# A change to a kernel

A Trainium2 kernel in raw Bass. Each change is traced through the code before it is run; then its result is given, and at the end why.

## The inputs

From the reference program:

~~~python
D_MODEL = 1024
BATCH = 1
SEQ = 512
DEPTH = 1
MIX_WIDTH = D_MODEL
CONV_WIDTH = MIX_WIDTH // 2
CONV_GROUPS = 8
CONV_K = 3
HGRN_WIDTH = MIX_WIDTH - CONV_WIDTH
HGRN_HEAD_DIM = 128
HGRN_HEADS = HGRN_WIDTH // HGRN_HEAD_DIM
CHUNK = 64
IN_COLS = 3 * CONV_WIDTH + 4 * HGRN_WIDTH
N_MEM = 256
MEM_HEADS = 4
MEM_HEAD_DIM = D_MODEL // MEM_HEADS
PEER_HEADS = 8
PEER_N_KEYS = 128
PEER_N_EXPERTS = PEER_N_KEYS * PEER_N_KEYS
PEER_DK = 128
PEER_TOPK = 16
PEER_BLOCK = 128
EPS = 1e-6
kernel_name = "hymba_conv_hgrn2_memxattn_peer"
_drawn_inputs = setup_inputs
def setup_inputs(seed: int = 0) -> dict:
    key = jax.random.key(seed)
    ks = jax.random.split(key, 24)
    f32 = jnp.float32
    L, D = DEPTH, D_MODEL
    def nrm(k, shape, scale):
        return jax.random.normal(k, shape, f32) * scale
    def gain(k, shape):
        return 1.0 + 0.02 * jax.random.normal(k, shape, f32)
    return {
        "x": jax.random.normal(ks[0], (BATCH, SEQ, D), f32),
        "mem": jax.random.normal(ks[1], (BATCH, N_MEM, D), f32),
        "mix_norm_w": gain(ks[2], (L, D)),
        "w_in": nrm(ks[3], (L, D, IN_COLS), D ** -0.5),
        "conv_w": nrm(ks[4], (L, CONV_K, CONV_WIDTH), CONV_K ** -0.5),
        "conv_norm_w": gain(ks[5], (L, CONV_WIDTH)),
        "hgrn_lb_logits": 0.1 * jax.random.normal(ks[6], (L + 1, HGRN_WIDTH), f32),
        "hgrn_norm_w": gain(ks[7], (L, HGRN_WIDTH)),
        "w_out": nrm(ks[8], (L, MIX_WIDTH, D), MIX_WIDTH ** -0.5),
        "xattn_norm_w": gain(ks[9], (L, D)),
        "mem_norm_w": gain(ks[10], (L, D)),
        "wq_mem": nrm(ks[11], (L, D, D), D ** -0.5),
        "wkv_mem": nrm(ks[12], (L, D, 2 * D), D ** -0.5),
        "wo_mem": nrm(ks[13], (L, D, D), D ** -0.5),
        "ffn_norm_w": gain(ks[14], (L, D)),
        "peer_w_query": nrm(ks[15], (L, D, PEER_HEADS * 2 * PEER_DK), D ** -0.5),
        "peer_sub_keys": nrm(ks[16], (L, PEER_HEADS, 2, PEER_N_KEYS, PEER_DK), PEER_DK ** -0.5),
        "peer_down": nrm(ks[17], (L, PEER_N_EXPERTS, D), D ** -0.5),
        "peer_up": nrm(ks[18], (L, PEER_N_EXPERTS, D), 0.5),
        "final_norm_w": gain(ks[19], (D,)),
    }
def setup_inputs(seed=0):
    import zlib
    import numpy as np
    out = dict(_drawn_inputs(seed))
    spreads = {}
    factors = {'hgrn_lb_logits': 4.178,
     'hgrn_norm_w': 3.102,
     'xattn_norm_w': 6.272,
     'mem_norm_w': 5.1,
     'final_norm_w': 8.062,
     'ffn_norm_w': 7.712}
    for name, (base, spread) in spreads.items():
        noise = np.random.default_rng([zlib.crc32(name.encode()), seed]).standard_normal(out[name].shape)
        drawn = base * np.exp(spread * noise) if base else spread * noise
        out[name] = __import__('jax').numpy.asarray(drawn.astype(out[name].dtype))
    for name, factor in factors.items():
        out[name] = (out[name] * factor).astype(out[name].dtype)
    return out
~~~

## The kernel

This version passes the check below. Parts that the changes do not touch are left out, as marked.

~~~python
from contextlib import ExitStack
import concourse.bass as bass
from concourse import mybir
F32 = mybir.dt.float32
F32R = mybir.dt.float32r
BF16 = mybir.dt.bfloat16
U32 = mybir.dt.uint32
ALU = mybir.AluOpType
ACT = mybir.ActivationFunctionType
AX_X = mybir.AxisListType.X
P = 128
D = 1024
KC = D // P
SEQ = 512
NT = SEQ // P
# ... lines 16 to 25 left out
NK = 128
# ... lines 27 to 29 left out
RING = 4
FRONT = 84
RAW0, RAW = 68, 8
QPOS = RAW0 + RAW
USED = FRONT + RAW
ST = NT - 1
DT = NT - 1
# ... lines 37 to 43 stand in the diff
STEPS = DN // TB
HOTS = 3
PER_GROUP = 6
GROUPS = STEPS // PER_GROUP
DURING = AHEAD + PER_GROUP * GROUPS
DCH = DN // CH
FAR = DCH - 1
GT = 4
# ... lines 52 to 73 stand in the diff
FIRST_GATHER = 0
KEEP = 16
SPILL = NK - KEEP
def row_stream():
    stream, own, edge = [], 0, 0
    for k in range(ROWS):
        if edge < EDGE_SLOTS and k >= FIRST_EDGE:
            stream.append((True, edge))
# ... lines 82 to 90 left out
def build(nc, x_in, mem_in, vecs_in, final_in, ffn_in, front_w, keys_in, down_in, down_rows, up_in, out, gate_dram, hid_dram):
    ctx = ExitStack()
    with ctx:
        def sem(name):
            return ctx.enter_context(nc.semaphore(name))
        KB = 256
        with ExitStack() as over:
# ... lines 98 to 101 left out
            w_low = aliased("w_low", 28, [RING, D], 0)
            w_hi = aliased("w_high", 44, [RING, D], 44)
            hT_half = [aliased("hT_high", 60, [KC, SEQ], 60), aliased("hT_low", 76, [KC, SEQ], 76)]
# ... lines 105 to 120 left out
        kept = ctx.enter_context(nc.sbuf_tensor("kept", [P, 44 * KB], F32))
        under_w = ctx.enter_context(nc.sbuf_tensor("under_w", [P, 16 * KB], F32))
        arena = ctx.enter_context(nc.sbuf_tensor("arena", [P, int(147.5 * KB)], F32))
        psum = ctx.enter_context(nc.psum_tensor("psum", [P, 8, 512], F32))
        def at(kb, n, *dims):
            where, kb = (kept, kb) if kb < 44 else (under_w, kb - 44) if kb < 60 else (arena, kb - 60)
            a = where[:, int(kb * KB):int(kb * KB) + n]
            if len(dims) == 2:
                return a.rearrange("p (a b) -> p a b", a=dims[0])
            if len(dims) == 3:
                return a.rearrange("p (a b c) -> p a b c", a=dims[0], b=dims[1])
            return a
# ... lines 133 to 148 left out
        ring = at(28, RING * D, RING, D)
        hn = at(92, NT * D, NT, D)
# ... lines 151 to 183 left out
                self.hk = at(small + 6, rows * P, rows, P)
        dense_k, sparse_k = TopK(108, 124, 5), TopK(184, 92, 2)
        hk = dense_k.hk
        esum = at(27.75, 16)
# ... lines 188 to 200 stand in the diff
        fin_out = at(60, NT * D, NT, D)
        iota2 = psum[:, 3, 0:P].bitcast(BF16).rearrange("p (j r) -> p j r", r=2)
        gate_ps = psum[:, 3, P:P + 3 * P // 2]
        pieces = gate_ps.bitcast(BF16).rearrange("p (n q r) -> p n q r", q=3, r=2)
# ... lines 205 to 212 left out
        hid_ones = [at(156, 10 * DN, 10, DN), at(133, 3 * DN, 3, DN)] + [at(kb, DN, 1, DN) for kb in (114, 205.5, 138)]
        hid_kept = [at(kb, DN) for kb in [156 + 1.5 * j for j in range(10)] + [133, 134.5, 136, 114, 205.5, 138]]
        uraw = at(76, RING_U * D, RING_U, D)
        wraw = at(108, 4 * DN, 4, DN)
        gates = [at(kb, FAR * GT * CH, FAR, GT * CH) for kb in (116, 45, 50, 55)]
        hidr = at(60, 4 * DN, 4, DN)
        ld_mem, ld_vec, ld_fin, ld_last = (sem(n) for n in ("ld_mem", "ld_vec", "ld_fin", "ld_keys_and_ffn"))
        ld_x = [sem(f"ld_x{t}") for t in range(NT)]
# ... lines 221 to 227 stand in the diff
        ld_c = [sem(f"ld_up_rows{j}") for j in range(RING_C)]
        dot_done, gel3_ready, sparse_added = sem("dot_done"), sem("gel3_ready"), sem("sparse_added")
        up_high, up_low = sem("up_high"), sem("up_low")
        consts = sem("consts")
        class Norm:
            def __init__(self, name, src, dst, hT, tiles, gain, col, banks):
                self.src, self.dst, self.hT, self.tiles, self.gain, self.col, self.banks = src, dst, hT, tiles, gain, col, banks
                self.root, self.h, self.tr, self.high, self.ready = (
                    sem(f"{name}_{s}") for s in ("root", "h", "transposed", "high", "ready"))
# ... lines 237 to 245 left out
        bank_free = sem("bank_free")
        i_out, k_out, v_out = sem("i_out"), sem("k_out"), sem("v_out")
        rows_done = sem("i_and_v_done")
        lb_step = sem("lower_bound_step")
        fg_ready, logf_ready, G_ready, expG_ready, qk_ready = (
            sem(n) for n in ("fg_ready", "logf_ready", "G_ready", "expG_ready", "qk_ready"))
        conv_y, conv_sq, conv_sum, conv_root = (sem(n) for n in ("conv_y", "conv_sq", "conv_sum", "conv_root"))
        ke_tr, ke_out, a_done, a_ready = (sem(n) for n in ("ke_tr", "ke_out", "a_done", "a_ready"))
        u_done, s_ready, o_done, o_sq, o_sum, o_root = (
            sem(n) for n in ("u_done", "s_ready", "o_done", "o_sq", "o_sum", "o_root"))
        product_done, x_added_to = sem("output_product_done"), sem("x_mixed_then_attended")
        MIXED, MIX_PRODUCTS = 2 * NT, NT + 1
        q_out, sc_done, sc_max, sc_exp, p_ready, p_tr, pT_out, ao_done, ao_out = (
            sem(n) for n in ("q_out", "sc_done", "sc_max", "sc_exp", "p_ready", "p_tr", "pT_out", "ao_done", "ao_out"))
        qp_high, kv_high, kv_low = (sem(n) for n in ("q_then_p_high", "k_and_v_high", "k_and_v_low"))
        qp_out, pk_done, pk_out = sem("qp_out"), sem("pk_done"), sem("pk_out")
        KS = 4
        qs_out = sem("qs_out")
        best_ready, e_ready, hk_ready, hk_tr, hkT_out = (
            sem(n) for n in ("best_ready", "e_ready", "hk_ready", "hk_tr", "hkT_out"))
        hot_ready, gate_done, gate_out = (sem(n) for n in ("hot_ready", "gate_done", "gate_out"))
        stored = [sem(f"gates_stored{s}") for s in range(2)]
        ld_up = [sem(f"ld_up{s}") for s in range(RING_U)]
        ld_gate = [sem(f"ld_gate{s}") for s in range(4)]
        ld_hid = [sem(f"ld_hid{s}") for s in range(4)]
        hid_stored = [sem(f"hid_stored{s}") for s in range(2)]
        gelu_out, w_raw, w_high, w_ready, up_done, out_done, x_added = (
            sem(n) for n in ("gelu_out", "w_raw", "w_high", "w_ready", "up_done", "out_done", "x_added"))
        ao_high, y_high, y_ready = sem("ao_high"), sem("y_high"), sem("y_ready")
        fin_root, fin_y, out_stored = (sem(n) for n in ("fin_root", "fin_y", "out_stored"))
        edge_moved, edge_ones = sem("edge_moved"), sem("edge_ones")
        dve_step, act_step, pool_step = sem("dve_step"), sem("act_step"), sem("pool_step")
        class Steps:
            def __init__(self, eng, own):
                self.eng, self.own, self.n = eng, own, 0
            def put(self, ins):
                ins.then_inc(self.own, 1)
                self.n += 1
            def end(self):
                self.eng.wait_ge(self.own, self.n)
# ... lines 286 to 291 stand in the diff
        def kv_part(n):
            if n < 4:
                return [a[:, 2 * n:2 * n + 2, :] for a in (KT_half[0], KT, KT_half[1])]
# ... lines 295 to 297 left out
        def _(sp):
            def load_block(b, s):
                sp.dma_start(ring[:, s, :], front_w[bass.ds(b, 1)].rearrange("b p n -> (b p) n")).then_inc(wt[s], 16)
            def load_down(i, s):
                sp.dma_start(ring[:, s, :], down_in[bass.ds(i, 1)].rearrange("b p n -> (b p) n")).then_inc(wt[s], 16)
# ... lines 303 to 320 left out
            def load_up(i, s):
                sp.dma_start(uraw[:, up_slot(s), :], up_in[bass.ds(i, 1)].rearrange("b p n -> (b p) n")).then_inc(ld_up[s], 16)
            def load_gates(i, s):
                sp.dma_start(gates[s], gate_dram[:, :, bass.ds(i * CH, GT * CH)]).then_inc(ld_gate[s], 16)
            def load_hid(i, s):
                sp.dma_start(hidr[:, s, 0:DE], hid_dram[bass.ds(i, 1)].rearrange("b p n -> (b p) n")).then_inc(ld_hid[s], 16)
# ... lines 327 to 382 left out
        def _(pool):
# ... lines 384 to 398 left out
            def low(b, s):
                pool.wait_ge(high_ready, b + 1)
                nc.gpsimd.tensor_tensor(w_low[:, s, :], ring[:, s, :], w_hi[:, s, :].bitcast(F32),
                                        ALU.subtract).then_inc(low_ready, 1)
            nc.gpsimd.memset(aT, 0.0).then_inc(consts, 1)
            def kv_low_part(n):
                pool.wait_ge(kv_high, n + 1)
                high, raw, lo = kv_part(n)
                nc.gpsimd.tensor_tensor(lo, raw, high.bitcast(F32), ALU.subtract).then_inc(kv_low, 1)
# ... lines 408 to 410 left out
            for b in range(40, 56):
                low(b, b % 4)
                if b < 46:
                    kv_low_part(b - 40)
                elif b >= 54:
                    kv_low_part(b - 54 + 6)
            with pool.Fori(14, FRONT // 4) as r:
# ... lines 418 to 435 stand in the diff
                if i == FIRST_GATHER:
                    pool.wait_ge(idx_ready, 1)
                    while k < 5:
                        down_row(k)
                        k += 1
                if i == FIRST_GATHER + 1:
                    while k < RING_A:
                        if k == 5:
                            pool.wait_ge(pk_done, KS + 4 * DT)
                        down_row(k)
                        k += 1
                while k < DOTS_A and i > FIRST_GATHER and (k - RING_A) * (AHEAD - 8 - FIRST_GATHER) < (i - FIRST_GATHER - 1) * (DOTS_A - RING_A):
                    down_row(k)
                    k += 1
            pool.wait_ge(hk_ready, DT - 1)
            pool.wait_ge(hk_tr, DT - 1)
            while k < DOTS_A + RING_B:
# ... lines 453 to 463 stand in the diff
                if k < RING:
                    pool.wait_ge(block_used, USED + NK - RING + k + 1)
                elif k == RING:
                    pool.wait_ge(block_used, USED + NK)
                if RING <= k < RING_C:
                    pool.wait_ge(up_done, k - RING + 1)
                if RING + 2 <= k < RING_C:
                    pool.wait_ge(w_raw, 2 * (3 if k == RING + 2 else 6))
                if k >= RING_C:
                    pool.wait_ge(sparse_added, k - RING_C + 1)
# ... lines 474 to 479 stand in the diff
            act.sem_inc(bank_free, 4)
            act.sem_inc(gelu_out, 2)
            act.sem_inc(gate_out, 3)
            step = Steps(act, act_step)
            def square(u, t):
                step.end()
                step.put(nc.scalar.activation(junk, u.src[:, t, :], ACT.Square, accum_out=ss[:, u.col + t:u.col + t + 1]))
# ... lines 487 to 491 left out
            def norm_tiles(u, landed, count):
                for t in range(u.tiles):
                    act.wait_ge(landed[t], count[t])
# ... lines 495 to 502 left out
            def high(b, s, landed):
                act.wait_ge(wt[s], landed)
                nc.scalar.activation(w_hi[:, s, :], ring[:, s, :], ACT.Copy).then_inc(high_ready, 1)
            def high_up(i, s, landed):
                act.wait_ge(ld_up[s], landed)
                nc.scalar.activation(up_hi[:, s % 4, :], uraw[:, up_slot(s), :], ACT.Copy).then_inc(up_high, 1)
            def weight_high(i, s):
                act.wait_ge(w_raw, i * 2 + 2)
                nc.scalar.activation(wgt_half[0][:, s, :], wraw[:, s, :], ACT.Copy).then_inc(w_high, 1)
            def ahead(b):
# ... lines 513 to 604 left out
            def kv_high_part(n):
# ... lines 606 to 609 left out
                high, raw, _ = kv_part(n)
# ... lines 611 to 632 left out
            def attention_exp(h):
# ... lines 634 to 636 left out
                for t in range(NT):
                    bank = 2 * ((h + 1) % 2) + t // 2
# ... lines 639 to 684 left out
            def query_out(n):
# ... lines 686 to 688 left out
                j, bank = (n + RAW) % 16, 4 + n % 4
# ... lines 690 to 716 left out
            def early(i, s, landed, used, slot_free, done, first=False):
# ... lines 718 to 723 left out
                nc.scalar.activation(hid[s % 2], psum[:, 4 + s % 2, 0:DE], ACT.Gelu).then_inc(gelu_out, 1)
# ... lines 725 to 727 left out
            def early_at(i):
                early(i, i % 4, 16 * ((USED + i + 2) // 4 + 1), USED + i + 1, 16 * (i // 2) if i > 1 else None, i + 3, i == 0)
            def early_tiles(i0, i1):
                with act.Fori(i0 // 4, i1 // 4) as r:
                    for s in range(4):
                        early(r * 4 + s, s, r * 16 + 16 * ((USED + s + 2) // 4 + 1), r * 4 + (USED + s + 1),
# ... lines 734 to 743 stand in the diff
                    .then_inc(hkT_out, 1)
# ... lines 745 to 762 stand in the diff
                    turned_out(CHOSEN[1])
            for i in range(EXP_AT[-1], AHEAD - 1):
                early_at(i)
            act.wait_ge(hk_tr, 2)
            turned_out(CHOSEN[2])
            early_at(AHEAD - 1)
            def store_gates(c, q):
                rows = P // PIECES
                act.dma_start(gate_dram[:, c, q * rows * CH:(q + 1) * rows * CH],
                              stage[:, c % 2, q * rows:(q + 1) * rows, :].rearrange("p i n -> p (i n)"))\
                    .then_inc(stored[c % 2], 16)
            for n in range(STEPS):
# ... lines 775 to 777 left out
                if n == GEL_AT:
                    act.wait_ge(dot_done, EDGE_DONE)
                    step(nc.scalar.activation(edge_gel, edge_dot, ACT.Gelu))
                if GEL_AT <= n < GEL_AT + PARTS:
                    q = n - GEL_AT
                    act.dma_start(edge_back[E0:P, q * EDGE_SLOTS:(q + 1) * EDGE_SLOTS],
                                  edge_gel[q * EDGE:(q + 1) * EDGE, :]).then_inc(edge_moved, 16)
                if n == LAST_TURN:
                    act.wait_ge(hk_tr, DT)
                    turned_out(CHOSEN[0])
                    early_at(AHEAD + n + 1)
                if k == 0 and c >= 2:
                    act.wait_ge(stored[c % 2], 16 * PIECES * (c // 2))
                for m in (2 * n, 2 * n + 1):
                    act.wait_ge(gate_done, m + 1)
# ... lines 793 to 802 left out
            for j in range(KEEP):
                i = SPILL + j
                if j == 0:
                    act.wait_ge(stored[0], 16 * PIECES * ((FAR + 1) // 2))
# ... lines 807 to 812 left out
                nc.scalar.activation(hid_kept[j][:, 0:DE], psum[:, 4 + i % 2, 0:DE], ACT.Gelu).then_inc(gelu_out, 1)
                if i == NK - 4:
                    act.wait_ge(dot_done, ROWS)
                    high_up(0, 0, 16)
# ... lines 817 to 823 stand in the diff
            for s in range(2, 4):
                high_up(s, s, 16)
                weight_high(s, s)
            for u in range(4, RING_U):
# ... lines 828 to 838 stand in the diff
                    act.wait_ge(sparse_added, SLOTS)
                elif n < NT - 1:
                    act.wait_ge(x_added, 2 * t + 2)
# ... lines 842 to 854 left out
        def _(dve):
            step = Steps(dve, dve_step)
            def norm_rows(u):
# ... lines 858 to 862 left out
                if whole < u.tiles:
                    dve.wait_ge(u.root, 2)
                    for c in (slice(0, D // 2), slice(D // 2, D)) if u is not mixn else (slice(0, D),):
                        for t in range(whole, u.tiles):
                            nc.vector.tensor_scalar(u.dst[:, t, c], u.src[:, t, c], rs[:, u.col + t:u.col + t + 1], None,
                                                    ALU.mult).then_inc(u.h, 1)
            def norm_gain(u):
                for k in range(KC):
                    dve.wait_ge(u.high, k + 1)
                    nc.vector.scalar_tensor_tensor(u.hT[1][:, k, 0:u.tiles * P], psum[:, u.banks[k % 4], 0:u.tiles * P],
                                                   vec[:, u.gain + k:u.gain + k + 1], u.hT[0][:, k, 0:u.tiles * P].bitcast(F32),
                                                   ALU.mult, ALU.subtract).then_inc(u.ready, 1)
# ... lines 875 to 919 left out
            def states(h):
                dve.wait_ge(u_done, h + 1)
                for n in range(NCH - 1):
# ... lines 923 to 925 left out
                    else:
                        ins = nc.vector.scalar_tensor_tensor(S[:, h, n + 1, :], S[:, h, n, :], decay[:, h, n:n + 1], u,
# ... lines 928 to 989 left out
            def attended(h):
                for c in range(2):
                    dve.wait_ge(ao_high, 2 * h + c + 1)
                    nc.vector.tensor_tensor(hT_half[1][:, 2 * h + c, :], psum[:, 6 + c, :],
                                            hT_half[0][:, 2 * h + c, :].bitcast(F32), ALU.subtract).then_inc(ao_out, 1)
            def attention_q_low(b):
                dve.wait_ge(qp_high, b + 1)
                nc.vector.tensor_tensor(qT_half[1][:, b, :], psum[:, QB[b % 4], :], qT_half[0][:, b, :].bitcast(F32),
                                        ALU.subtract).then_inc(q_out, 1)
            def attention_p_low(h):
                for m in range(MT):
                    dve.wait_ge(qp_high, KC + MT * h + m + 1)
                    nc.vector.tensor_tensor(pT_half[1][:, h % 2, m, :], psum[:, 4 + m, :], pT_half[0][:, h % 2, m, :].bitcast(F32),
                                            ALU.subtract).then_inc(pT_out, 1)
# ... lines 1004 to 1019 left out
            for n, t in enumerate(TILES_LAST):
                residual(MIX_PRODUCTS, 1, t, n)
                if n == 1:
                    dve.wait_ge(ffns.root, 1)
                    nc.vector.tensor_scalar(hn[:, ST, :], x[:, ST, :], rs[:, ffns.col:ffns.col + 1], None, ALU.mult)\
                        .then_inc(ffns.h, 1)
            norm_rows(ffnn)
            dve.wait_ge(ffns.high, 1)
            nc.vector.tensor_tensor(hT_half[1][:, :, DN:SEQ], hT_s, hT_half[0][:, :, DN:SEQ].bitcast(F32), ALU.subtract)\
                .then_inc(ffns.high, 1)
# ... lines 1030 to 1040 stand in the diff
                        dve.wait_ge(edge_moved, 16 * PARTS)
                        step(nc.vector.tensor_tensor(h_chunks, edge_h, ffn_row.rearrange("p (k n) -> p k n", k=KC), ALU.mult))
# ... lines 1043 to 1049 stand in the diff
                for values, vals, index in lists:
                    step.put(nc.vector.max(vals[:, 0:8], values))
                k = dots(k, between[0])
                step.end()
                for values, vals, index in lists:
                    step.put(nc.vector.max_index(index[:, 0:8], vals[:, 0:8], values))
                    step.put(nc.vector.match_replace(values, vals[:, 0:8], values, NEG))
# ... lines 1057 to 1130 left out
            nc.vector.scalar_tensor_tensor(idx3.bitcast(U32), sparse_k.hk[:, 0, :], float(NK), sparse_k.hk[:, 1, :],
                                           ALU.mult, ALU.add).then_inc(idx_ready, 1)
# ... lines 1133 to 1137 left out
            dve.wait_ge(pk_out, KS + 4 * DT)
            kd = 0
            def gate_pieces(gate, where, rest):
                step(nc.vector.tensor_scalar(where[:, 0, :].bitcast(U32), gate.bitcast(U32), UPPER, None, ALU.bitwise_and))
                step(nc.vector.tensor_tensor(rest, gate, where[:, 0, :], ALU.subtract))
                step(nc.vector.tensor_scalar(where[:, 1, :].bitcast(U32), rest.bitcast(U32), UPPER, None, ALU.bitwise_and))
                nc.vector.tensor_tensor(where[:, 2, :], rest, where[:, 1, :], ALU.subtract).then_inc(hk_ready, 1)
            for n, t in enumerate(CHOSEN):
                kd = choose(score[:, t, :], dense_k, kd, DOTS_SCORES, DOTS_CAND, DOTS_HOT, hk if n else hk_last, max(n - 1, 0))
                if n:
                    step(gates_of(dense_k, gate_f, n + 2))
                    gate_pieces(gate_f, hk[:, 2:5, :], gate_r)
# ... lines 1150 to 1157 stand in the diff
                    return hkT[:, q, n * PAIRS:(n + 1) * PAIRS, :].rearrange("p n (j r) -> p n j r", j=1).to_broadcast([P, PAIRS, P, 2])
                if n:
                    dve.wait_ge(hot_ready, 2 * n)
                if n % (P // TB) == 0:
                    t = n // (P // TB)
                    step.put(nc.vector.tensor_copy(
# ... lines 1164 to 1171 left out
                nc.vector.tensor_tensor(
                    hot_g[:, s], hot_i.rearrange("p (n q) i r -> p n q i r", q=1).to_broadcast(each),
                    pieces[:, m:m + PAIRS].rearrange("p n q (i r) -> p n q i r", i=1).to_broadcast(each), ALU.mult)\
                    .then_inc(hot_ready, 1)
            for n in range(STEPS):
                if n == 0:
                    dve.wait_ge(hkT_out, 2 * (DT - 1))
                if n == DN // TB - P // TB:
# ... lines 1180 to 1193 stand in the diff
                nc.vector.memset(ones_of[:, :, DE:DN], 1.0).then_inc(edge_ones, 1)
            def low_up(i, s):
                dve.wait_ge(up_high, i + 1)
                nc.vector.tensor_tensor(up_lo[:, up_slot(s), :], uraw[:, up_slot(s), :], up_hi[:, s % 4, :].bitcast(F32),
                                        ALU.subtract).then_inc(up_low, 1)
            def sparse_up(k, s, landed, added):
                dve.wait_ge(ld_c[s], landed)
                if added is not None:
                    dve.wait_ge(sparse_added, added)
                nc.vector.scalar_tensor_tensor(x[:, ST, :], rows_c[s], w3[:, bass.ds(k, 1)], x[:, ST, :],
                                               ALU.mult, ALU.add).then_inc(sparse_added, 1)
            def weigh(i, s, quad, gate_landed, landed, block, kept_hid=None):
                dve.wait_ge(ld_gate[quad], gate_landed)
                if kept_hid is None:
                    dve.wait_ge(ld_hid[s % 4], landed)
                else:
                    dve.wait_ge(gelu_out, landed)
                h = hidr[:, s % 4, :] if kept_hid is None else kept_hid
                nc.vector.tensor_tensor(
                    wraw[:, s % 4, 0:FAR * CH].rearrange("p (c n) -> p c n", n=CH),
                    h[:, 0:FAR * CH].rearrange("p (c n) -> p c n", n=CH),
                    gates[quad][:, :, (s % 4) * CH:(s % 4 + 1) * CH], ALU.mult).then_inc(w_raw, 1)
                nc.vector.tensor_tensor(
                    wraw[:, s % 4, FAR * CH:].rearrange("p (i n) -> p i n", i=1),
                    h[:, FAR * CH:].rearrange("p (i n) -> p i n", i=1),
                    stage[:, FAR % 2, bass.ds(block, 1), :], ALU.mult).then_inc(w_raw, 1)
            def weight_low(i, s):
                dve.wait_ge(w_high, i + 1)
                nc.vector.tensor_tensor(wgt_half[1][:, s, :], wraw[:, s, :], wgt_half[0][:, s, :].bitcast(F32),
                                        ALU.subtract).then_inc(w_ready, 1)
            dve.wait_ge(gate_out, 2 * STEPS + 3)
            dve.wait_ge(edge_ones, len(hid_ones))
            weigh(0, 0, 0, 16, SPILL + 3, SPILL, hid_kept[0])
            for s in range(15):
                low_up(s, s % RING_U)
                weigh(s + 1, s + 1, (s + 1) // 4, 16, SPILL + s + 4, SPILL + s + 1, hid_kept[s + 1])
# ... lines 1230 to 1241 stand in the diff
                    weight_low(r * 16 + (s - 1), (s - 1) % 4)
                    sparse_up(r * 16 + (s - 2), (s - 2) % 8, r * 32 + 16 * ((s - 2) // 8 + 1), r * 16 + (s - 2))
            low_up(NK - 1, RING_U - 1)
            weight_low(NK - 1, 3)
            for k in (NK - 2, NK - 1):
                sparse_up(k, k % 8, 16 * (NK // RING_C), k)
            def accumulate(o):
                dve.wait_ge(out_done, o + 1)
                xs = x[:, o // 2, (o % 2) * 512:(o % 2 + 1) * 512]
                nc.vector.tensor_tensor(xs, xs, psum[:, o, :], ALU.add).then_inc(x_added, 1)
            def final(n, t, halves=(slice(0, D),)):
                dve.wait_ge(fin_root, n + 1)
                for c in halves:
                    nc.vector.scalar_tensor_tensor(fin_out[:, t, c], x[:, t, c], rs[:, t:t + 1], fin_w[:, c],
                                                   ALU.mult, ALU.mult).then_inc(fin_y, 1)
# ... lines 1257 to 1271 left out
        def _(pe):
# ... lines 1273 to 1280 left out
            def turn_tiles(u):
# ... lines 1282 to 1289 left out
                pe.wait_ge(u.h, u.tiles + 2 if u is attn else u.tiles)
            def turn(u):
                turn_tiles(u)
                for k in range(4, KC):
                    pe.wait_ge(u.ready, k - 3)
                    turn_chunk(u, k)
            def three(out, lhs, rhs, first, last):
# ... lines 1297 to 1304 stand in the diff
                ins.then_inc(block_used, 1)
            def turned_columns(u, b, bank):
                turn_tiles(u)
                if u is mixn:
                    keep_warm(1)
                pe.wait_ge(low_ready, b + 1)
# ... lines 1311 to 1318 left out
            def rows(b, lhs, banks, k0, tile_done=None, order=None):
                pe.wait_ge(low_ready, b + 1)
# ... lines 1321 to 1545 left out
            for c in range(4 * DT):
                g, t = KEY_ORDER[c // DT], c % DT
                pe.wait_ge(qp_out, max(c // DT * 4 + 4, {4: 13, 5: 14}.get(PB[c], 0)))
                if c >= 4:
                    pe.wait_ge(pk_out, KS + (c - 1 if c >= 10 else c - 3))
                for hp in range(4 * g, 4 * g + 4):
# ... lines 1552 to 1560 stand in the diff
                    pe.wait_ge(gate_out, n * 2 + (m + 1))
                    for t in range(4 * m, 4 * m + 4):
                        for q in range(3):
                            ins = nc.tensor.matmul(psum[:, (2 * h + m) % 3, t % 4 * P:(t % 4 + 1) * P],
                                                   hot_j[:, h % HOTS, t // 2, :, t % 2], hot_g[:, h % HOTS, t // 2, q, :, t % 2],
                                                   start=(q == 0), stop=(q == 2))
                    ins.then_inc(gate_done, 1)
# ... lines 1568 to 1571 left out
            def second_product(i, s, first=False):
                pe.wait_ge(up_low, i + 1)
                pe.wait_ge(w_ready, i + 1)
                for o in range(2 * DT):
                    if first and o in (4, 5):
                        pe.wait_ge(gelu_out, NK + o - 3)
                    ins = three(psum[:, o, :], *up_operands(o, s), first, False)
                ins.then_inc(up_done, 1)
# ... lines 1580 to 1599 left out
            pe.wait_ge(hkT_out, 2 * (DT - 1))
# ... lines 1601 to 1604 left out
            for n in range(LAST_TURN // 12 * 12, STEPS):
                if n != LAST_TURN + 1:
                    first_product(AHEAD + n, n % 4)
                if n == LAST_TURN:
                    pe.wait_ge(gate_out, 2 * n + 3)
                    turn_indices(DT, hk_last, split_last)
# ... lines 1611 to 1619 stand in the diff
                second_product(s, s)
            with pe.Fori(1, NK // RING_U - 1) as r:
                for s in range(RING_U):
                    second_product(r * RING_U + s, s)
            for s in range(RING_U - 2):
                second_product(NK - RING_U + s, s)
            pe.wait_ge(up_low, NK)
            pe.wait_ge(w_ready, NK)
# ... lines 1628 to 1670 left out
~~~

## The check

Each version is built for the chip and then run in the instruction-level simulator with its race detector on. The run must end, and the outputs must be finite and agree with the reference within bounds. A version can fail by a data race, a semaphore race, a deadlock, NaN or inf, wrong values, a read of memory that it has not written, or a refusal by the build. The simulator fills memory that was never written with NaN and refuses most reads of bytes that still belong to an earlier tile.

## Change 1, to the kernel above

~~~diff
--- before.py
+++ after.py
@@ -37,7 +37,7 @@
 DN = DT * P
 TILES_LAST = (ST, 0, 1, 2)
 CHOSEN = (DT - 1,) + tuple(range(DT - 1))
-EXP_AT = (16, 32, 52)
+EXP_AT = (16, 36, 56)
 TURN_AT = (20, 40, 60)
 AHEAD = TURN_AT[-1]
 TB = 8
@@ -52,22 +52,28 @@
 PIECES = 8
 PIECES_AT = (1, 1, 1, 1, 1, 1, 2, 0)
 SLOTS = PH * TK
-RING_A, RING_B, RING_C = 7, 4, 8
+RING_A, RING_B, RING_E, RING_C = 7, 4, 5, 8
+RING_L = 3
 RING_U = 8
-EDGE = 32
+EDGE = 64
 PARTS = P // EDGE
 EDGE_SLOTS = SLOTS // PARTS
 DE = DN - EDGE
-E0, E_BASE = P - EDGE, P - 32
-ROWS = SLOTS + EDGE_SLOTS
-FIRST_EDGE = 44
-GEL_AT, SPLIT_AT, LAST_TURN = 12, 20, 28
-DOTS_SCORES = (3, 3, 3, 3)
+E0 = P - EDGE
+LATE = 40
+LATE_FROM, LATE_GEL, LATE_W = 16, 56, 64
+OWN = SLOTS - LATE
+ROWS = OWN + EDGE_SLOTS
+FIRST_EDGE = 24
+GEL_AT, SPLIT_AT, LAST_TURN = 25, 27, 28
+DOTS_SCORES = (2, 2, 2, 2)
 DOTS_CAND = (1, 1, 1, 1)
-DOTS_HOT = 6
-DOTS_A = DT * (sum(DOTS_SCORES) + sum(DOTS_CAND) + DOTS_HOT)
-DOTS_STEP = (0, 0) + (2,) * 10 + (1, 2, 2) * 12
-DOTS_END = (1,) * 14
+DOTS_HOT = 4
+DOTS_LULL = 6
+DOTS_A = DT * (sum(DOTS_SCORES) + sum(DOTS_CAND) + DOTS_HOT) + DOTS_LULL
+DOTS_STEP = (0, 0) + (1, 2) * 23
+DOTS_END = (3, 2) * 5 + (2, 2)
+DOTS_E = DOTS_A + 68
 ROWS1, COLS2 = 3, 4
 CANDS = ROWS1 * TK + (TK - ROWS1) * COLS2
 UPPER = 0xFFFF0000
@@ -188,13 +194,15 @@
         hkT = at(132.5, 5 * DN // 2).bitcast(BF16).rearrange("p (a n r) -> p a n r", a=5, r=2)
         hid = [at(138, DE), at(204, DE)]
         hk_last, split_last = at(136.25, 2 * P, 2, P), at(26, 3 * P, 3, P)
-        edge_idx, edge_dot, edge_gel = (at(137.25 + 0.125 * j, EDGE_SLOTS) for j in range(3))
+        edge_idx, edge_dot, edge_gel = (at(137.25 + 0.25 * j, EDGE_SLOTS) for j in range(3))
         idx_last, edge_back = at(17, SLOTS), at(18, SLOTS)
         edge_h, own_h = (at(kb, KC * SEQ, KC, SEQ)[:, :, DN:SEQ] for kb in (60, 76))
         idx3, gate3, dot3, gel3, w3 = (at(23.5 + 0.5 * j, SLOTS) for j in range(5))
         ffn_row = at(180, D)
         rows_a = [at(184 + 4 * j if j < 5 else 152 + 4 * j, D) for j in range(RING_A)]
         rows_b = [at(116 + 4 * j, D) for j in range(RING_B)]
+        rows_e = [at(kb, D) for kb in (108, 140, 144, 148, 152)]
+        rows_l = [at(kb, D) for kb in (164, 168, 133)]
         rows_c = [at(kb, D) for kb in (28, 32, 36, 40, 68, 72, 156, 160)]
         h_row = psum[:, 6:8, :].rearrange("p a b -> p (a b)")
         h_chunks = psum[:, 6:8, :].rearrange("p a (k n) -> p (a k) n", k=KC // 2)
@@ -221,7 +229,7 @@
         wt = [sem(f"weight_slot{s}") for s in range(RING)]
         block_used = sem("block_used")
         high_ready = sem("high_ready")
-        low_ready = sem("low_ready")
+        low_ready, end_low_ready = sem("low_ready"), sem("end_low_ready")
         idx_ready = sem("idx_ready")
         ld_a = [sem(f"ld_down_rows_a{j}") for j in range(RING_A)]
         ld_b = [sem(f"ld_down_rows_b{j}") for j in range(RING_B)]
@@ -286,6 +294,19 @@
             def __call__(self, ins):
                 self.put(ins)
                 self.end()
+        def dve_low(i):
+            return DURING <= i < NK - 6 and i % 2 == 1
+        def row_place(k):
+            if k < DOTS_A:
+                return rows_a[k % RING_A], ld_a[k % RING_A], k // RING_A, k - RING_A if k >= RING_A else None
+            if k < DOTS_E:
+                j = k - DOTS_A
+                return rows_b[j % RING_B], ld_b[j % RING_B], j // RING_B, k - RING_B if j >= RING_B else None
+            j, turn = (k - DOTS_E) % (RING_B + RING_E), (k - DOTS_E) // (RING_B + RING_E)
+            if j < RING_B:
+                return rows_b[j], ld_b[j], (DOTS_E - DOTS_A) // RING_B + turn, k - (RING_B + RING_E if turn else RING_B)
+            return rows_e[j - RING_B], ld_a[j - RING_B], len(range(j - RING_B, DOTS_A, RING_A)) + turn, k - (RING_B + RING_E) if turn else None
+        LATE_BASE = [sum(row_place(k)[1] is ld_b[j] for k in range(ROWS)) for j in range(RING_L)]
         block = ctx.enter_context(nc.Block())
         def up_slot(u):
             return (u + RING_U // 2) % RING_U
@@ -418,18 +439,18 @@
                 for s in range(4):
                     low(r * 4 + s, s)
             def down_row(k):
-                if k < DOTS_A:
-                    slot, landed, ring, ahead = k % RING_A, ld_a, rows_a, RING_A
-                else:
-                    slot, landed, ring, ahead = (k - DOTS_A) % RING_B, ld_b, rows_b, RING_B
-                if k - ahead >= (0 if k < DOTS_A else DOTS_A):
-                    pool.wait_ge(dot_done, k - ahead + 1)
+                tile, landed, _, before = row_place(k)
+                if before is not None:
+                    pool.wait_ge(dot_done, before + 1)
+                elif k == DOTS_E + RING_B:
+                    pool.wait_ge(gate_done, 2 * STEPS)
+                elif k == DOTS_E + RING_B + 1:
+                    pool.wait_ge(stored[0], 16 * PIECES * ((FAR + 1) // 2))
                 edge, j = STREAM[k]
                 if edge and j == 0:
                     pool.wait_ge(edge_moved, 2 * 16 * PARTS)
-                nc.gpsimd.indirect_dma_start(ring[slot], None, down_rows, bass.IndirectOffsetOnAxis(
-                    (edge_idx if edge else idx3)[:, j:j + 1].bitcast(U32), 0))\
-                    .then_inc(landed[slot], 16)
+                nc.gpsimd.indirect_dma_start(tile, None, down_rows, bass.IndirectOffsetOnAxis(
+                    (edge_idx if edge else idx3)[:, j:j + 1].bitcast(U32), 0)).then_inc(landed, 16)
             k = 0
             for i in range(AHEAD + 2):
                 low(FRONT + i, i % 4)
@@ -453,11 +474,15 @@
                 down_row(k)
                 k += 1
             for i in range(AHEAD + 2, NK):
-                low(FRONT + i, i % 4)
-                for _ in range(DOTS_STEP[i - AHEAD] if i < DURING else DOTS_END[i - DURING] if i - DURING < len(DOTS_END) else ROWS):
+                if not dve_low(i):
+                    low(FRONT + i, i % 4)
+                for _ in range(DOTS_STEP[i - AHEAD] if i < DURING else DOTS_END[i - DURING] if i - DURING < len(DOTS_END) else 0):
                     if k < ROWS:
                         down_row(k)
                         k += 1
+                if DURING + 2 <= i < DURING + 2 + RING_E and k < ROWS:
+                    down_row(k)
+                    k += 1
             assert k == ROWS
             up_rows = up_in.rearrange("b p n -> (b p) n")
             for k in range(SLOTS):
@@ -474,6 +499,15 @@
                 nc.gpsimd.indirect_dma_start(rows_c[k % RING_C], None, up_rows,
                                              bass.IndirectOffsetOnAxis(idx3[:, k:k + 1].bitcast(U32), 0))\
                     .then_inc(ld_c[k % RING_C], 16)
+                d = k - LATE_FROM - 4
+                if 0 <= d < LATE:
+                    if d == 0:
+                        pool.wait_ge(w_raw, 2 * KEEP)
+                    if d >= RING_L:
+                        pool.wait_ge(dot_done, ROWS + d - RING_L + 1)
+                    nc.gpsimd.indirect_dma_start(rows_l[d % RING_L], None, down_rows,
+                                                 bass.IndirectOffsetOnAxis(idx3[:, OWN + d:OWN + d + 1].bitcast(U32), 0))\
+                        .then_inc(ld_b[d % RING_L], 16)
         @block.scalar
         def _(act):
             act.dma_start(vec, vecs_in).then_inc(ld_vec, 16)
@@ -734,10 +768,11 @@
                               r * 32 + 16 * (s // 2), r * 4 + (s + 3))
             for i in range(4):
                 early_at(i)
-            for q in range(PARTS):
+            for q in range(4):
                 early_at(4 + q)
-                act.dma_start(edge_h[q * EDGE:(q + 1) * EDGE], hn[E0:P, DT - 1, :].rearrange("p (k n) -> p k n", k=KC))\
-                    .then_inc(edge_moved, 16)
+                if q < PARTS:
+                    act.dma_start(edge_h[q * EDGE:(q + 1) * EDGE], hn[E0:P, DT - 1, :].rearrange("p (k n) -> p k n", k=KC))\
+                        .then_inc(edge_moved, 16)
             def turned_out(t):
                 here = slice(t * P // 2, (t + 1) * P // 2)
                 nc.scalar.activation(hkT[:, 0:4, here, :], psum[:, 0, :].rearrange("p (a n r) -> p a n r", a=4, r=2), ACT.Copy)\
@@ -745,18 +780,18 @@
                 nc.scalar.activation(hkT[:, 4, here, :], psum[:, 2, 0:P].rearrange("p (n r) -> p n r", r=2), ACT.Copy)\
                     .then_inc(hkT_out, 1)
             for n in range(DT):
-                early_tiles((4 + PARTS, TURN_AT[0], TURN_AT[1])[n], EXP_AT[n])
+                early_tiles((8, TURN_AT[0], TURN_AT[1])[n], EXP_AT[n])
                 act.wait_ge(best_ready, n + 2)
                 nc.scalar.activation(dense_k.ebest, dense_k.ebest, ACT.Exp).then_inc(e_ready, 1)
                 if n == 0:
                     early_at(EXP_AT[0])
-                    for q in range(PARTS):
-                        if q < 3:
-                            early_at(EXP_AT[0] + 1 + q)
+                    for q in range(3):
+                        early_at(EXP_AT[0] + 1 + q)
                         if q == 0:
                             act.wait_ge(idx_ready, 2)
-                        act.dma_start(edge_idx[q * EDGE:(q + 1) * EDGE, :],
-                                      idx_last[E0:P, q * EDGE_SLOTS:(q + 1) * EDGE_SLOTS]).then_inc(edge_moved, 16)
+                        if q < PARTS:
+                            act.dma_start(edge_idx[q * EDGE:(q + 1) * EDGE, :],
+                                          idx_last[E0:P, q * EDGE_SLOTS:(q + 1) * EDGE_SLOTS]).then_inc(edge_moved, 16)
                 elif n == 1:
                     early_tiles(EXP_AT[n], TURN_AT[n])
                     act.wait_ge(hk_tr, 1)
@@ -817,7 +852,7 @@
                     weight_high(0, 0)
                 if i == NK - 3:
                     act.wait_ge(dot_done, ROWS)
-                    nc.scalar.activation(gel3, dot3, ACT.Gelu).then_inc(gel3_ready, 1)
+                    nc.scalar.activation(gel3[:, 0:OWN], dot3[:, 0:OWN], ACT.Gelu).then_inc(gel3_ready, 1)
                 if i == NK - 2:
                     high_up(1, 1, 16)
                     weight_high(1, 1)
@@ -828,11 +863,16 @@
                 act.wait_ge(up_done, u - 3)
                 high_up(u, u, 16)
                 weight_high(u, u % 4)
-            with act.Fori(1, NK // RING_U) as r:
-                for s in range(RING_U):
-                    act.wait_ge(up_done, r * RING_U + (s - 3))
-                    high_up(r * RING_U + s, s, r * 16 + 16)
-                    weight_high(r * RING_U + s, s % 4)
+            def up_highs(r0, r1):
+                with act.Fori(r0, r1) as r:
+                    for s in range(RING_U):
+                        act.wait_ge(up_done, r * RING_U + (s - 3))
+                        high_up(r * RING_U + s, s, r * 16 + 16)
+                        weight_high(r * RING_U + s, s % 4)
+            up_highs(1, LATE_GEL // RING_U)
+            act.wait_ge(dot_done, ROWS + LATE)
+            nc.scalar.activation(gel3[:, OWN:SLOTS], dot3[:, OWN:SLOTS], ACT.Gelu).then_inc(gel3_ready, 1)
+            up_highs(LATE_GEL // RING_U, NK // RING_U)
             act.preload_act_table_set("natural_log_exp_and_others")
             for n, t in enumerate(TILES_LAST):
                 if t == ST:
@@ -1030,11 +1070,8 @@
             norm_gain(ffnn)
             def dots(first, count):
                 for k in range(first, first + count):
-                    if k < DOTS_A:
-                        slot, landed, ring, n = k % RING_A, ld_a, rows_a, k // RING_A
-                    else:
-                        slot, landed, ring, n = (k - DOTS_A) % RING_B, ld_b, rows_b, (k - DOTS_A) // RING_B
-                    dve.wait_ge(landed[slot], 16 * (n + 1))
+                    tile, landed, n, _ = row_place(k)
+                    dve.wait_ge(landed, 16 * (n + 1))
                     edge, j = STREAM[k]
                     if k == FIRST_EDGE:
                         dve.wait_ge(dot_done, k)
@@ -1043,7 +1080,7 @@
                     elif k == EDGE_DONE:
                         dve.wait_ge(dot_done, k)
                         step(nc.vector.tensor_copy(h_chunks, own_h))
-                    nc.vector.tensor_tensor_reduce(ring[slot], ring[slot], h_row, 1.0, 0.0, ALU.mult, ALU.add,
+                    nc.vector.tensor_tensor_reduce(tile, tile, h_row, 1.0, 0.0, ALU.mult, ALU.add,
                                                    (edge_dot if edge else dot3)[:, j:j + 1]).then_inc(dot_done, 1)
                 return first + count
             def top16(lists, k, between):
@@ -1150,8 +1187,9 @@
                 else:
                     nc.vector.scalar_tensor_tensor(idx_last.bitcast(U32), hk_last[:, 0, :], float(NK), hk_last[:, 1, :],
                                                    ALU.mult, ALU.add).then_inc(idx_ready, 1)
-                    step.put(nc.vector.memset(edge_back[E_BASE:P, :], 1.0))
+                    step.put(nc.vector.memset(edge_back[E0:P, :], 1.0))
                     step(gates_of(dense_k, split_last[:, 2, :], n + 2))
+            kd = dots(kd, DOTS_LULL)
             assert kd == DOTS_A
             def hots(n, s):
                 def index(q):
@@ -1180,14 +1218,20 @@
                     dve.wait_ge(hkT_out, 2 * DT)
                 if n == SPLIT_AT:
                     dve.wait_ge(edge_moved, 3 * 16 * PARTS)
-                    step(nc.vector.tensor_tensor(split_last[E_BASE:P, 2, :], split_last[E_BASE:P, 2, :], edge_back[E_BASE:P, :],
+                    step(nc.vector.tensor_tensor(split_last[E0:P, 2, :], split_last[E0:P, 2, :], edge_back[E0:P, :],
                                                  ALU.mult))
                     gate_pieces(split_last[:, 2, :], split_last, idx_last)
                 if n >= HOTS:
                     dve.wait_ge(gate_done, 2 * (n + 1 - HOTS))
                 hots(n, n % HOTS)
                 kd = dots(kd, DOTS_STEP[n])
-            kd = dots(kd, ROWS - kd)
+            for i in range(DURING, DURING + len(DOTS_END)):
+                if dve_low(i):
+                    dve.wait_ge(high_ready, FRONT + i + 1)
+                    nc.vector.tensor_tensor(w_low[:, i % 4, :], ring[:, i % 4, :], w_hi[:, i % 4, :].bitcast(F32),
+                                            ALU.subtract).then_inc(end_low_ready, 1)
+                kd = dots(kd, DOTS_END[i - DURING])
+            assert kd == ROWS
             dve.wait_ge(gate_done, 2 * STEPS)
             dve.wait_ge(stored[0], 16 * PIECES * ((FAR + 1) // 2))
             for ones_of in hid_ones:
@@ -1230,12 +1274,24 @@
                 weight_low(s, s % 4)
                 if s == 0:
                     dve.wait_ge(gel3_ready, 1)
-                    step(nc.vector.tensor_tensor(w3, gel3, gate3, ALU.mult))
+                    step(nc.vector.tensor_tensor(w3[:, 0:OWN], gel3[:, 0:OWN], gate3[:, 0:OWN], ALU.mult))
                 else:
                     sparse_up(s - 1, (s - 1) % 8, 16 * ((s - 1) // 8 + 1), s - 1 if s > 1 else None)
             dve.wait_ge(block_used, USED + NK)
             step(nc.vector.memset(hidr[:, :, DE:DN], 1.0))
-            with dve.Fori(1, NK // 16) as r:
+            for u in range(16, LATE_W):
+                low_up(u - 1, (u - 1) % RING_U)
+                weigh(u, u % 16, u % 16 // 4, u // 16 * 16 + 16, (u - 16) // 4 * 16 + 16, u - KEEP)
+                weight_low(u - 1, (u - 1) % 4)
+                if LATE_FROM <= u < LATE_FROM + LATE:
+                    d = u - LATE_FROM
+                    dve.wait_ge(ld_b[d % RING_L], 16 * (LATE_BASE[d % RING_L] + d // RING_L + 1))
+                    nc.vector.tensor_tensor_reduce(rows_l[d % RING_L], rows_l[d % RING_L], h_row, 1.0, 0.0, ALU.mult, ALU.add,
+                                                   dot3[:, OWN + d:OWN + d + 1]).then_inc(dot_done, 1)
+                sparse_up(u - 2, (u - 2) % 8, 16 * ((u - 2) // 8 + 1), u - 2)
+            dve.wait_ge(gel3_ready, 2)
+            step(nc.vector.tensor_tensor(w3[:, OWN:SLOTS], gel3[:, OWN:SLOTS], gate3[:, OWN:SLOTS], ALU.mult))
+            with dve.Fori(LATE_W // 16, NK // 16) as r:
                 for s in range(16):
                     low_up(r * 16 + (s - 1), (s - 1) % RING_U)
                     weigh(r * 16 + s, s, s // 4, r * 16 + 16, r * 64 + (16 * (s // 4 + 1) - 64), r * 16 + (s - KEEP))
@@ -1297,8 +1353,8 @@
                 nc.tensor.matmul(out, lhs[0], rhs[0], start=first, stop=False)
                 nc.tensor.matmul(out, lhs[0], rhs[1], start=False, stop=False)
                 return nc.tensor.matmul(out, lhs[1], rhs[0], start=False, stop=last)
-            def columns(b, s, rhs, n, bank):
-                pe.wait_ge(low_ready, b + 1)
+            def columns(b, s, rhs, n, bank, lows=None):
+                pe.wait_ge(low_ready, b + 1 if lows is None else lows)
                 for k in range(KC):
                     ins = three(psum[:, bank, 0:n], [w[:, s % 4, k * P:(k + 1) * P] for w in w_half],
                                 [r[:, k, 0:n] for r in rhs], k == 0, k == KC - 1)
@@ -1552,9 +1608,9 @@
                     ins = nc.tensor.matmul(psum[:, PB[c], hp % 4 * NK:(hp % 4 + 1) * NK], qpT[:, hp, t * P:(t + 1) * P],
                                            keysT[:, hp, :], start=True, stop=True)
                 ins.then_inc(pk_done, 1)
-            def first_product(i, s):
+            def first_product(i, s, lows=None):
                 pe.wait_ge(gelu_out, i + 1)
-                columns(i + FRONT, s, hT_half, DE, 4 + s % 2)
+                columns(i + FRONT, s, hT_half, DE, 4 + s % 2, lows)
             def gate_step(n, h):
                 pe.wait_ge(hot_ready, n * 2 + 2)
                 for m in range(2):
@@ -1611,9 +1667,10 @@
                     first_product(AHEAD + n + 1, (n + 1) % 4)
                     pe.wait_ge(hkT_out, 2 * DT)
                 gate_step(n, n % 12)
-            with pe.Fori(DURING // 4, NK // 4) as r:
-                for s in range(4):
-                    first_product(r * 4 + s, s)
+            for i in range(DURING, NK):
+                if dve_low(i):
+                    pe.wait_ge(end_low_ready, sum(dve_low(j) for j in range(i + 1)))
+                first_product(i, i % 4, FRONT + sum(not dve_low(j) for j in range(i + 1)))
             pe.wait_ge(gate_out, 2 * STEPS + 3)
             second_product(0, 0, first=True)
             for s in range(1, RING_U):
~~~

### Trace

**Step 1. The diff in order.**
- Constants: `EXP_AT`, `EDGE=64`, `LATE=40`, `OWN`, `ROWS`, `FIRST_EDGE`, the `DOTS_*` tables, `DOTS_E`.
- Buffers: `edge_idx/edge_dot/edge_gel` spacing 0.25; `rows_e` at 108 and 140..152; `rows_l` at 164, 168, 133.
- Semaphores: `end_low_ready` is added.
- Helpers: `dve_low`, `row_place`, `LATE_BASE`.
- Pool: `down_row` uses `row_place`; lows with `dve_low(i)` are skipped; five extra gather turns; late gathers into `rows_l` on `ld_b`.
- Act: edge DMAs for two parts, `gel3` split in two, `up_highs` split.
- DVE: `dots` via `row_place`, lull dots, edge multiply from `E0`, end lows, an unrolled range up to `LATE_W`, split `w3`.
- PE: `columns` takes `lows`; the end loop is unrolled with waits on `end_low_ready`.

**Step 2. Numbers.** DT = 3 and DN = 384, so STEPS = 48, GROUPS = 8, AHEAD = 60, DURING = 60 + 48 = 108. SLOTS = 128, PARTS = 2, EDGE_SLOTS = 64, DE = 320, OWN = 88, ROWS = 152. DOTS_A = 3·(8 + 4 + 4) + 6 = 54. `DOTS_STEP` has 48 entries and sums to 69. `DOTS_END = (3, 2) * 5 + (2, 2)` has 12 entries and sums to 29. 54 + 69 + 29 = 152, so DVE's `assert kd == ROWS` holds. DOTS_E = 122.

**Step 3. Do the small edge buffers overlap?** `hk_last` covers 136.25 to 137.25. The three edge arrays of 64 floats take 137.25 to 138.0, and `hid[0]` starts at 138. They touch without overlapping. `E0` = 64 is a quadrant start, and both SBUF inputs of the edge multiply start there.

**Step 4. Do the `row_place` counts agree?** `rows_b` has 68/4 = 17 uses per slot before k = 122, and the new branch gives 17 + turn. At k = 122 the predecessor is 118; at k = 131 it is 122. `rows_e[0..4]` use `ld_a[0..4]`, each raised 8 times in 54 rows, so the first wait is 16·9. Exact.

**Step 5. Can the `edge_moved` wait of 32 at k = 24 be met by index DMAs instead?** The dot first waits on `landed` for gather 24, and the pool issues that gather only after `edge_moved` ≥ 64, all four DMAs. The full count closes the question. `SPLIT_AT` = 27 waits for 96, which is six DMAs; the last two are issued by Act at n = 25 and 26.

**Step 6. Can the gather pacing stall the early tiles?** The pool issues k while (k−7)·52 < (i−1)·47. Before Act's early tile 35, the gathers of i = 34 reach k = 36 and need `dot_done` 30. The dots of n = 1 are 16..31, and `gates_of(..., n + 2)` stands after `choose`; the body of `choose` is left out, so where exactly the exp wait sits is not shown. For n = 2, k = 53 needs `dot_done` 47, out of dots 32..47. No cycle shows in the printed lines.

**Step 7. Does k = 126 stall the steps?** The pool has k = 58 at i = 62 and adds 69 by i = 107, so k = 126 is issued at i = 107, behind `low(FRONT + 107)`. It waits for `gate_done` 96. PE's last step needs product 107, whose low precedes that wait, and DVE's step 47 needs dots only through 122. The wait can be met.

**Step 8. Who computes each low from i = 108 on?** `return DURING <= i < NK - 6 and i % 2 == 1` means 108 <= i < 122, odd: 109, 111, 113, 115, 117, 119, 121. That is seven blocks. The pool runs `if not dve_low(i): low(FRONT + i, i % 4)`, so it skips all seven.

DVE runs `for i in range(DURING, DURING + len(DOTS_END))`, which is range(108, 120). Its first trip, 108, gives no low; 109 gives the first; 119, the last trip, gives the sixth. i = 121 is never visited. Does another printed line supply it? After the loop come the assert, two waits and the `ones_of` memsets; `.then_inc(end_low_ready, 1)` appears only inside that loop. The lines from this loop through the memsets are fully visible. `end_low_ready` therefore ends at 6.

**Step 9. What does PE ask?** `for i in range(DURING, NK)`: at i = 108 it waits for `low_ready` 84 + 109 = 193. At i = 109 it waits for `end_low_ready` 1 and `low_ready` 193. At i = 119 the wait is 6, which is met. At i = 120 only `low_ready` is needed. At i = 121, `sum(dve_low(j) for j in range(122))` = 7, so `pe.wait_ge(end_low_ready, 7)` meets a semaphore that stops at 6. PE never issues product 121 and `block_used` stalls. Act then waits for product 121 before its Gelu, DVE waits on `gelu_out` in `weigh`, and the pool waits on `block_used` for `rows_c`. Nothing releases PE.

**Step 10. Could the wrong length be in the table?** Twelve entries are needed for the row sum, and `NK - 6` is literal. Only a bound of at most 121 would match; 122 does not.

**Step 11. Late rows, briefly.** The first `rows_l` gather at k = 20 waits for `w_raw` 32, after `weigh(15)`, which frees the kept hid tiles at 133 and 164..171. `h_row` is in banks 6 and 7, while `second_product` writes banks 0..5. The late dot d waits on `ld_b[d % 3]` at `LATE_BASE` plus its turn. `gel3_ready` 2 arrives after `dot_done` ROWS + 40. Column splits 0:88 and 88:128 are disjoint. No fault appears here, and this part is never reached in full.

**Step 12. Weighing.** The missing seventh increment of `end_low_ready` does not depend on the schedule. No printed access before it is unordered. The forecast is that PE stops for ever at first product 121, the other engines stop behind it, and the run ends as a deadlock.

Verdict before the run: it deadlocks (chance of passing: 3 in 100).

### Result

The version deadlocked.

~~~text
DeadlockException: Deadlock detected!
simulate(): machine quiescent with 10 timeline(s) still parked — deadlock:
  The program has branches, so an instruction said to be still to come may never run.
  Core 0: PE is stuck at I-13123 (EventSemaphore, just before kernel.py:1353): end_low_ready (Sem115) is 6 and must be >= 7. Everything found on this core that adds to it has run; DVE I-6255 (TensorTensor, kernel.py:1231) is the last in program order.
  Core 0: PL is stuck at I-1649 (TensorTensor, kernel.py:422): high_ready (Sem113) is 208 and must be >= 209. ACT I-4216 (Activation, kernel.py:539) would add 1, but comes 2 instructions after I-4213, where ACT is stuck; 3 more instructions would add to it.
  Core 0: SP is stuck at I-233 (DMACopy, kernel.py:323): block_used (Sem112) is 213 and must be >= 214. PE I-13147 (Matmult, kernel.py:1355) would add 1, but comes 24 instructions after I-13123, where PE is stuck; 6 more instructions would add to it.
  Core 0: DVE is stuck at I-6270 (EventSemaphore, just before kernel.py:1256): ld_gate0 (Sem228) is 0 and must be >= 16. SP I-241 (DMACopy, kernel.py:345) would add 16, but comes 4 instructions after I-233, where SP is stuc
~~~

## Trying a fix

Steps 8 and 9 found it: PE stands at `end_low_ready` 6 of 7; the message, cut at its end, shows the rest queued behind. `dve_low` must end where DVE's loop ends, giving block 121 back to the pool; extra `DOTS_END` entries would instead delay DVE's tail.

~~~diff
--- before.py
+++ after.py
@@ -296,5 +296,5 @@
                 self.end()
         def dve_low(i):
-            return DURING <= i < NK - 6 and i % 2 == 1
+            return DURING <= i < DURING + len(DOTS_END) and i % 2 == 1
         def row_place(k):
             if k < DOTS_A:
~~~

The bound becomes 120, so DVE's six lows are 109 to 119 and the pool makes 121. PE derives both counts from `dve_low`: `end_low_ready` 6 at 119, `low_ready` 84 + 116 = 200 at 121, 206 at the end. The pool was already waiting at block 124, so its path to 121 is open. The remaining risk is the never-completed tail: late gathers into `rows_l` and the split `gel3` and `w3`, whose printed waits agree. Chance of passing: 85 in 100.

The patched version passed the check.

The passing run confirms that PE goes on once the pool makes block 121, and that the late rows and the split `gel3` complete; it was not run on a chip. The patch cures the fault and gives up nothing that the failing version computed. "would instead delay DVE's tail" was not timed: two zero entries in `DOTS_END` would also supply the seventh increment.

## Why change 1 failed

The deciding rule comes from the code: a wait cannot exceed the total of its increments. A chip would hang too, since no instruction in the program supplies the seventh. Before the change the pool made the low of each block in this stretch and PE waited for these lows on `low_ready` alone, so one loop fed one count and no share could fall between two engines.

The trace in hindsight. The trace's forecast was right, and steps 8 and 9 decided it. Step 9 is false in its tail. "DVE waits on `gelu_out` in `weigh`": the first wait in `weigh` is on `ld_gate[quad]`, and the message has DVE stuck at `ld_gate0` 0, needing 16. "the pool waits on `block_used` for `rows_c`": the pool is stuck earlier, in `low`, at `high_ready` 208, needing 209. Step 10 is false in "Twelve entries are needed for the row sum": two more entries of zero would leave the sum at 29. Step 6 rested partly on the left-out body of `choose`; the run reached product 121, so the doubts of steps 6 and 7 about the early tiles and k = 126 did not come true. The late rows of step 11 were never reached in full in the failing version; the patched version passes with them.

To carry over. When a change shares one series of blocks between two engines by a predicate, list the blocks that the predicate gives away and the trips of the loop that must take them, and compare the consumer's last semaphore count with the number of increments.
